# A change to a kernel

A Trainium2 kernel in Tile for eight cores. Each change is traced through the code before it is run; then its result is given, and at the end why.

## The inputs

From the reference program:

~~~python
D_MODEL = 1024
BATCH = 1
SEQ = 512
DEPTH = 2
CTX_LEN = 256
GRID_W = 64
N_MIXERS = 3
E_BRANCH = 2 * D_MODEL
MLA_HEADS = D_MODEL // 64
MLA_NOPE = 128
MLA_ROPE = 64
MLA_V = 128
MLA_WIDTH = MLA_HEADS * MLA_V
MLA_Q_RANK = D_MODEL // 4
MLA_KV_RANK = D_MODEL // 8
MLA_SPLITS = (MLA_Q_RANK, MLA_Q_RANK + MLA_KV_RANK, MLA_Q_RANK + MLA_KV_RANK + MLA_ROPE)
MLA_IN = MLA_Q_RANK + MLA_KV_RANK + MLA_ROPE + MLA_WIDTH
ROPE_BASE = 10000.0
Q_BLOCK = 128
S5_GROUP = 16
S5_GROUPS = E_BRANCH // S5_GROUP
S5_STATE = 64
S5_CHUNK = 128
DT_MIN = 0.001
DT_MAX = 0.1
CONV_WIDTH = 31
CONV_PAD = CONV_WIDTH // 2
DEEPNORM_ALPHA = (2.0 * DEPTH) ** 0.25
DEEPNORM_BETA = (8.0 * DEPTH) ** -0.25
NORM_EPS = 1e-6
kernel_name = "hybrid_mla_s5_conformer_dit_block"
~~~

The reference program's inputs, by name, type and shape, before any split over the cores:

~~~text
x: bfloat16 [1, 512, 1024]
c: bfloat16 [1, 1024]
ctx: bfloat16 [1, 256, 1024]
c_ctx: bfloat16 [1024]
w_mod: bfloat16 [2, 1024, 3072]
b_mod: bfloat16 [2, 3072]
ln_g: bfloat16 [2, 1024]
ln_b: bfloat16 [2, 1024]
mla_w_in: bfloat16 [1, 1024, 2496]
mla_q_norm: bfloat16 [1, 256]
mla_kv_norm: bfloat16 [1, 128]
mla_w_uq: bfloat16 [1, 256, 3072]
mla_w_uk: bfloat16 [1, 128, 16, 128]
mla_w_uv: bfloat16 [1, 128, 16, 128]
mla_w_out: bfloat16 [1, 2048, 1024]
s5_w_in: bfloat16 [1, 1024, 4096]
s5_lam_re: bfloat16 [1, 2, 128, 64]
s5_lam_im: bfloat16 [1, 2, 128, 64]
s5_log_dt: bfloat16 [1, 2, 128]
s5_b_re: bfloat16 [1, 2, 128, 64, 16]
s5_b_im: bfloat16 [1, 2, 128, 64, 16]
s5_c_re: bfloat16 [1, 2, 128, 16, 64]
s5_c_im: bfloat16 [1, 2, 128, 16, 64]
s5_d: bfloat16 [1, 2048]
s5_w_glu: bfloat16 [1, 2048, 4096]
s5_b_glu: bfloat16 [1, 4096]
s5_w_out: bfloat16 [1, 2048, 1024]
cv_w_in: bfloat16 [0, 1024, 6144]
cv_dw: bfloat16 [0, 31, 2048]
cv_dw_b: bfloat16 [0, 2048]
cv_ln_g: bfloat16 [0, 2048]
cv_ln_b: bfloat16 [0, 2048]
cv_w_out: bfloat16 [0, 2048, 1024]
~~~

## The kernel

This version passes the check below. Parts that the changes do not touch are left out, as marked.

~~~python
import math
import numpy as np
import concourse.bass as bass
from concourse import mybir
from concourse.masks import make_identity
BF = mybir.dt.bfloat16
F32 = mybir.dt.float32
ALU = mybir.AluOpType
AF = mybir.ActivationFunctionType
AX = mybir.AxisListType
ALL8 = ("core_a", "core_b", "hbm")
RG = [list(range(8))]
SCALE = 192.0 ** -0.5
ALPHA = 4.0 ** 0.25
EPS = 1e-6
TWO_PI = 2.0 * math.pi * (1.0 - 1e-6)
MAGIC = 1.5 * 2.0 ** 23
WARMA, WARM0, WARMB, WARMC, WARM2 = 0, 8, 4, 1, 4
PUMP_A, PUMP_O, PUMP_Q = ((1, 1, 1), (1, 1, 1), (1, 1, 1), (1, 2, 1), (1, 2, 1), (0, 0, 0)), 3, 2
def input_shard_spec():
    return {
        "x": (None, ALL8, None),
        "ctx": (None, ALL8, None),
        "w_mod": (None, None, ALL8),
        "b_mod": (None, ALL8),
        "mla_w_uq": (None, None, ALL8),
        "mla_w_uk": (None, None, ALL8, None),
        "mla_w_uv": (None, None, ALL8, None),
        "s5_lam_re": (None, None, ALL8, None),
        "s5_lam_im": (None, None, ALL8, None),
        "s5_log_dt": (None, None, ALL8),
        "s5_b_re": (None, None, ALL8, None, None),
        "s5_b_im": (None, None, ALL8, None, None),
        "s5_c_re": (None, None, ALL8, None, None),
        "s5_c_im": (None, None, ALL8, None, None),
        "s5_d": (None, ALL8),
    }
def _rope_tables():
    t = np.arange(512)
    r, c = (t // 64).astype(np.float32), (t % 64).astype(np.float32)
    inv = (np.float32(10000.0) ** (-np.arange(16, dtype=np.float32) / np.float32(16))).astype(np.float32)
    ar, ac = r[:, None] * inv, c[:, None] * inv
    ang = np.concatenate([ar, ar, ac, ac], -1).astype(np.float32)
    return np.cos(ang).astype(np.float32), np.sin(ang).astype(np.float32)
def _constants():
    cos, sin = _rope_tables()
    sgn = np.concatenate([-np.ones(16), np.ones(16), -np.ones(16), np.ones(16)]).astype(np.float32)
    kr = np.zeros((8, 96, 128), np.float32)
    for r in range(8):
        kr[r, :64, :64] = cos[64 * r:64 * r + 64]
        kr[r, :64, 64:] = sin[64 * r:64 * r + 64] * sgn
        kr[r, 64:, :64] = 1.0
    qt = np.zeros((128, 2, 64), np.float32)
    for h in range(2):
        for cs_, tab in enumerate((cos, sin)):
            qt[64 * h:64 * h + 32, cs_, 0:8] = tab[::64, 0:32].T * SCALE
            qt[64 * h + 32:64 * h + 64, cs_, :] = tab[0:64, 32:64].T * SCALE
    qt = qt.reshape(128, 128)
    ct = np.zeros((128, 48 + 48 + 17 + 16 + 128 + 32 + 128), np.float32)
    ct[:, 0:48] = np.arange(48)
    ct[:, 48:96] = 47 - np.arange(48)
    ct[:, 96:113] = np.arange(17)
    ct[:, 113:129] = (np.arange(128)[:, None] % 16) == np.arange(16)[None, :]
    ct[:, 129:257] = 0.5 * ((np.arange(128)[:, None] % 64) == (np.arange(128)[None, :] % 64))
    ct[:, 257:289] = (np.arange(128)[:, None] % 32) == np.arange(32)[None, :]
    ct[:, 289:417] = 0.25 * ((np.arange(128)[:, None] % 32) == (np.arange(128)[None, :] % 32))
    return kr, qt, ct
LIFE = dict(
    crow=0, bmrow=0, gnb=0, krtab=0, wdn=0, wm0=0, csil=0, crem=0, mmine0=0, xT=0, hf32=0, hh=0, hl=0, ssq=0, sqj=0, rst=0, qk=0,
    rt=0, snd=0, ctab=1, wrot=2, wrope=2, wuq=1, wuk=1, wT=1, wabs=2, qtab=2, wga=1, HA=1, qa=3, qf=3, qp=3, r1=2, r2=2, G=3, ckn=3, oT=3, vT=4, wuv=3,
    pe=3, pt=3, nm=3, sm=3, rs=3, gT=3, VG=4, wm1=3, cs=3, mmine1=3, wout0=4, xp=8, gtb0=4, gr0=4, sel=5, st=4, mv=4, rs0=4, h2s=5,
    lngb=5, gr1=7, us=6, U=7, Vb=6, W=6, Z=6, rta=6, rtb=6, xa0=6, xa1=6, xa2=6, xa3=6,
    X=7, Win=6, CA=7, Tt=7, Ct=6, St=6, dec=6, yg=7, ysn=8, YG0=8, YG1=8, wu=6, wg=8, wgl=8, H2=8, xrow=0, bgrow=8,
    lamr=0, ldt=0, LT=3, y17=3, f17=3, t17=3, m17=3, yk=3, tk=3, s17=3, c17=3, brawr=5, brawi=5, crwr=5, crwi=5, bt=5, drow=5,
)
LIFE.update(rta=6, W=6, Z=6, xa=6, xb=6, Vb0=6, Vb1=6, rta0=6, rta1=6, W0=6, W1=6, Z0=6, Z1=6, xa0=6, xa1=6, xb0=6, xb1=6, Vb00=6, Vb01=6, Vb10=6, Vb11=6, rtb0=6, rtb1=6, rtb2=6, rtb3=6, yg0=7, yg1=7, dI=5, mg0=1, mg1=6, hm=5, xn=5, gr0=2, uT=6, usel=6, xres=8, sel1=8, pw0=5, pw1=5, pw=5, nidb=5, lnrow=1)
LIFE.update(xlat=4, xctx=4, xpl=8, xpc=4, xnl=5, xnc=5, h2l=5, h2c=5, hml=5, hmc=5, msl=8, msc=5, stl=4, stc=4, mvl=4, mvc=4)
LIFE.update({n: 3.5 for n in ("oT", "pe", "pt", "ckn", "wuv", "nm", "sm", "rs", "gT")})
LIFE.update({n: 2 for n in ("y17", "f17", "t17", "yk", "tk", "s17", "c17", "m17")})
for _n in ("Pp", "BB", "CC", "Bbd", "px", "pa", "pb", "dcol", "Kc", "kt0", "kt1"):
    LIFE[_n] = 5
def _life(name):
    return LIFE.get(name, 3 if name.startswith("p_") else 5 if name.startswith("px") else 99)
def _top(name):
    return _life(name) >= 4 and name not in ("wout0", "wout1", "wgl", "H2", "YG0", "YG1", "OG") or name.startswith("p_")
class Arena:
    def __init__(self, pool, size):
        self.pool, self.size, self.placed, self.stage, self.rings = pool, size, [], 0, {}
    def sb(self, shape, dt, name, life=None, top=None):
        if life is None:
            life = _life(name)
        n = 1
        for d in shape[1:]:
            n *= d
        n = -(-n * (4 if dt == F32 else 2) // 32) * 32
        busy = [(o, m) for o, m, b in sorted(self.placed) if b >= self.stage]
        if _top(name) if top is None else top:
            off = self.size - n
            for o, m in sorted(busy, key=lambda e: -(e[0] + e[1])):
                if off < o + m and off + n > o:
                    off = o - n
        else:
            off = 0
            for o, m in busy:
                if off + n > o and off < o + m:
                    off = o + m
        assert 0 <= off and off + n <= self.size, (name, off, n, self.stage)
        self.placed.append((off, n, life))
        return self.pool.tile(shape, dt, name=name, offset=off)
    def tile(self, shape, dt, name, tag=None, bufs=2):
        tag = tag or name
        r = self.rings.setdefault(tag, [0, []])
        if len(r[1]) < bufs:
            r[1].append(self.sb(shape, dt, name=tag if bufs == 1 else f"{tag}{len(r[1])}", life=_life(tag), top=_top(tag)))
        t = r[1][r[0] % bufs]
        r[0] += 1
        return t
def kernel(tc, ins, outs):
    E = mybir.EngineType
    with tc.sbuf_pool(name="const", bufs=1) as cp, tc.psum_pool(name="ps", bufs=2) as ps, \
            tc.tile_pool(name="dram", bufs=1, space=bass.MemoryType.DRAM) as dr, \
            tc.manual_schedule(engines={E.PE, E.DVE, E.Activation, E.Pool, E.SP}):
        _body(tc, ins, outs, cp, ps, dr)
def _body(tc, ins, outs, cp, ps, dr):
    nc = tc.nc
    out = outs[0]
    V, S, P, T = nc.vector, nc.scalar, nc.gpsimd, nc.tensor
# ... lines 128 to 134 left out
    def psS():
        return ps.tile([128, 1024], F32, name="psS", tag="S", bufs=3)
    def psM(dt=F32):
        return ps.tile([128, 512 if dt == F32 else 1024], dt, name="psM" + ("f" if dt == F32 else "b"), tag="M")
    def after(dma, inst):
        tc.add_manual_dep(dma.ins, inst.ins.name, mybir.DependencyInfo(mybir.DependencyClass.Sync, mybir.DependencyReason.DATA), reason="load order")
        return dma
    def exchange(*pieces, stream=None):
        dsts = [b[0] for p in pieces for b in p]
        with tc.collective(replica_groups=RG, shared_outs=dsts, sems=len(pieces), stream=stream) as cc:
            incs = []
            for sem, piece in zip(cc.sems, pieces):
                inc = 0
                for dst, src, pat, kind in piece:
                    inc += cc.remote_dma_broadcast_einops(dst, src, remote_sem=sem, **{kind: pat})
                incs.append(inc)
            for sem, piece, inc in zip(cc.sems, pieces, incs):
                cc.wait_inc(sem, inc, acquire=[b[0] for b in piece])
    LD = nc.sync.dma_start
    LA = nc.scalar.dma_start
# ... lines 155 to 183 left out
    V.tensor_copy(out=idf[:], in_=idb[:])
    act_t = sb([128, 1], F32, "act_t")
    def act_table(func):
        S.activation(out=act_t[:], in_=nhalf[:], func=func)
    def warm(n, ring=None):
        w = (ring or psM)()
        for _ in range(n):
            T.matmul(w[:, 0:512], zero[:, 0:128], zero[:], start=True, stop=True)
    def rsqrt_eps(o, i, p):
        P.tensor_scalar(out=o, in0=i, scalar1=EPS, scalar2=None, op0=ALU.add)
        P.tensor_tensor(out=o, in0=o, in1=nhalf[0:p, :].to_broadcast([p, o.shape[1]]), op=ALU.pow)
    act_table(AF.Silu)
    csil = sb([16, 128], F32, "csil")
    S.activation(out=csil[:], in_=crow[:], func=AF.Silu)
# ... lines 198 to 201 left out
    V.tensor_copy(out=cs[:, 0, :], in_=pm[:, 0:16])
    V.tensor_tensor(out=crem[:, 0, :], in0=pm[:, 0:16], in1=cs[:, 0, :], op=ALU.subtract)
    V.tensor_copy(out=cs[:, 1, :], in_=crem[:, 0, :])
    V.tensor_tensor(out=cs[:, 2, :], in0=crem[:, 0, :], in1=cs[:, 1, :], op=ALU.subtract)
# ... lines 206 to 208 left out
    V.tensor_copy(out=bmT[:], in_=pmb[:, 0:6])
    box = {}
    prep = s5_prep(nc, tc, locals())
    def run(units, n=1000):
        for _ in range(min(n, len(units))):
            units.pop(0)()
    prep["raw"]()
    warm(WARMA)
    mods, mgs = {}, {}
    def mod_send(l):
        pm = psM()
        for t in range(3):
            for k in range(8):
                T.matmul(pm[:, 6 * t:6 * t + 6], wm[l][:, k, 128 * t:128 * t + 128], cs[:, :, k::8], start=(k == 0), stop=(k == 7))
        mine = sb([128, 3, 2], F32, f"mmine{l}")
        V.tensor_reduce(out=mine[:], in_=pm[:, 0:18].rearrange("p (t s c) -> p t c s", t=3, s=3), axis=AX.X, op=ALU.add)
        i = V.tensor_tensor(out=mine[:], in0=mine[:], in1=bmT[:, 3 * l:3 * l + 3].unsqueeze(2).to_broadcast([128, 3, 2]), op=ALU.add)
        m = sb([128, 24, 2], F32, f"mods{l}")
        exchange([(m[:].rearrange("p (r t) c -> p r (t c)", r=8), mine[:].rearrange("p t c -> p (t c)"), "R p f -> S p R f", "repeat")], stream="m")
        mods[l] = m
        return i
    def mod_recv(l):
        sc1 = sb([128, 8, 2], F32, f"sc1_{l}")
        V.tensor_scalar(out=sc1[:], in0=mods[l][:, 8:16, :], scalar1=1.0, scalar2=None, op0=ALU.add)
        mgs[l] = sb([128, 8, 2], BF, f"mg{l}")
        P.tensor_copy(out=mgs[l][:], in_=mods[l][:, 16:24, :])
        return mods[l], sc1
    sent = mod_send(0)
    after(LD(out=wdn[:, 4:8], in_=kpn(ins["mla_w_in"][0, 512:1024, 0:448])), box.get("gate", sent))
# ... lines 238 to 255 left out
    V.tensor_copy(out=xT[:].rearrange("p k t -> p (k t)"), in_=pxb[:, 0:768])
    prep["scan_angles"]()
    warm(WARM0)
    m0, sc0 = mod_recv(0)
    hf32 = sb([128, 8, 96], F32, "hf32")
# ... lines 261 to 268 left out
        S.activation(out=hh[:, sl, :], in_=hf32[:, sl, :], func=AF.Copy)
    for q in range(2):
        sl = slice(4 * q, 4 * q + 4)
        V.tensor_tensor(out=hl[:, sl, :], in0=hf32[:, sl, :], in1=hh[:, sl, :], op=ALU.subtract)
    HA = sb([128, 8, 768], BF, "HA")
    exchange([(HA[:, :, 0:512].rearrange("p k (r t) -> p k r t", r=8), hh[:, :, 0:64], "R p k t -> S p k R t", "repeat"),
              (HA[:, :, 512:768].rearrange("p k (r t) -> p k r t", r=8), hh[:, :, 64:96], "R p k t -> S p k R t", "repeat")], stream="h")
    prep["chunk_angles"]()
    pD = psS()
    for i, (k, hx) in enumerate([(k, hx) for hx in (hh, hl) for k in range(8)]):
        T.matmul(pD[0:96, 0:448], hx[:, k, :], wdn[:, k, :], start=(i == 0), stop=(i == 15))
# ... lines 280 to 286 left out
    V.tensor_copy(out=wrope[:].rearrange("p k (h n) -> p k h n", h=2), in_=wuq[:].rearrange("p k (h n) -> p k h n", h=2)[:, :, :, 128:192])
# ... lines 288 to 300 left out
        S.activation(out=sqj[:, 0:b - a], in_=pD[0:96, a:b], func=AF.Square, scale=(b - a) ** -0.5, accum_out=ssq[:, c:c + 1])
    for h in range(2):
        V.tensor_copy(out=wT[:, h].rearrange("p a c -> p (a c)"), in_=wtp[h][:, 0:384])
        if h == 0:
            rsqrt_eps(rst[:], ssq[:], 96)
    warm(WARMC, psS)
    pws = []
    pws_ = psS()
    for h in range(2):
        pw = pws_[:, 512 * h:512 * h + 512]
        for kt in range(2):
            T.matmul(pw[:, 128 * kt:128 * kt + 128], wT[:, h, 1 + kt, :], wT[:, h, 0, :], start=True, stop=True)
        pwv = pw[:, 0:256].rearrange("p (k c) -> p k c", k=2)
        pws.append(pwv)
    def gate_rows(l):
        mg = mgs[l]
        pg = psM(BF)
        for k in range(8):
            T.transpose(pg[0:2, 128 * k:128 * k + 128], mg[:, k, :], idb[:])
        gr = sb([2, 1024], BF, f"gr{l}")
        S.activation(out=gr[:], in_=pg[0:2, :], func=AF.Copy)
        return gr
    sel = sb([2, 96], BF, "sel")
    P.tensor_copy(out=sel[:, 0:64], in_=idb[0:2, 0:1].to_broadcast([2, 64]))
    P.tensor_copy(out=sel[:, 64:96], in_=idb[0:2, 1:2].to_broadcast([2, 32]))
    warm(WARMB)
    qk = sb([96, 512], F32, "qk")
    rt = sb([96, 2, 64], F32, "rt")
# ... lines 329 to 331 left out
    V.tensor_tensor(out=rt[:, 0, :], in0=pD[0:96, 384:448], in1=krtab[:, 0:64], op=ALU.mult)
    V.tensor_tensor(out=rt1[:, :, 0, :], in0=krp[:, :, 1, :], in1=ksn[:, :, 0, :], op=ALU.mult)
    V.tensor_tensor(out=rt1[:, :, 1, :], in0=krp[:, :, 0, :], in1=ksn[:, :, 1, :], op=ALU.mult)
    V.scalar_tensor_tensor(out=qk[:, 0:256], in0=pD[0:96, 0:256], scalar=rst[:, 0:1], in1=gnb[:, 0:256], op0=ALU.mult, op1=ALU.mult)
    V.tensor_tensor(out=qk[:, 384:512].rearrange("p (a b) -> p a b", a=2),
                    in0=rt[:, 0:1, :].to_broadcast([96, 2, 64]), in1=rt[:, 1:2, :].to_broadcast([96, 2, 64]), op=ALU.add)
    V.scalar_tensor_tensor(out=qk[:, 256:384], in0=pD[0:96, 256:384], scalar=rst[:, 1:2], in1=gnb[:, 256:384], op0=ALU.mult, op1=ALU.mult)
    pT = psM()
    snd = sb([128, 4, 2, 96], BF, "snd")
    G = sb([128, 4, 2, 768], BF, "G")
# ... lines 342 to 346 left out
        S.activation(out=snd[:, b0:b0 + 2, 0, :], in_=src, func=AF.Copy)
# ... lines 348 to 357 left out
        S.activation(out=wabs[:, h, :, 0, :], in_=pwv, func=AF.Copy, scale=SCALE)
        V.scalar_tensor_tensor(out=wabs[:, h, :, 1, :], in0=pwv, scalar=SCALE, in1=wabs[:, h, :, 0, :], op0=ALU.mult, op1=ALU.subtract)
# ... lines 360 to 379 left out
    xctx = sb([128, 256], BF, "xctx")
    for hf in range(2):
        LD(out=xlat[64 * hf:64 * hf + 64, :], in_=ins["x"][0][:, 512 * hf:512 * hf + 512])
    for q in range(4):
        LD(out=xctx[32 * q:32 * q + 32, :], in_=ins["ctx"][0][:, 256 * q:256 * q + 256])
    wuv = sb([128, 2, 128], BF, "wuv")
    LD(out=wuv[:], in_=ins["mla_w_uv"][0])
    LD(out=wm[1][:], in_=kpn(ins["w_mod"][1]))
    wout0 = sb([128, 16, 1024], BF, "wout0")
    for hf in range(8):
        LD(out=wout0[:, 2 * hf:2 * hf + 2, :], in_=kpn(ins["mla_w_out"][0, 256 * hf:256 * hf + 256, :]))
    qtab = sb([128, 2, 8, 64], F32, "qtab")
    def qtab_fill():
        for g in range(4):
            r = slice(32 * g, 32 * g + 32)
            src = (ctab[r, :, 0:8].unsqueeze(3) if g % 2 == 0 else ctab[r].unsqueeze(2)).to_broadcast([32, 2, 8, 64])
            P.tensor_copy(out=qtab[r], in_=src)
    qtab_fill()
    prep["factor"]()
    prep["scan_cos"]()
    gT = sb([128, 2, 768], BF, "gT")
    for h in range(2):
        pg = psS()
        for lo, hi in ((0, 512), (512, 768)):
            for k in range(8):
                T.matmul(pg[:, lo:hi], wga[:, k, 128 * h:128 * h + 128], HA[:, k, lo:hi], start=(k == 0), stop=(k == 7))
        S.activation(out=gT[:, h, :], in_=pg[:, 0:768], func=AF.Silu)
        if h == 0:
            prep["px"][0]()
            prep["px"][1]()
    gtb0 = sb([128, 768], BF, "gtb0")
    pg = psS()
    for hf in range(2):
        T.matmul(pg[64 * hf:64 * hf + 64, 0:512], sel[:, 0:64], gr0[:, 512 * hf:512 * hf + 512], start=True, stop=True)
    for q in range(4):
        T.matmul(pg[32 * q:32 * q + 32, 512:768], sel[:, 64:96], gr0[:, 256 * q:256 * q + 256], start=True, stop=True, tile_position=(0, 32 * q))
    act_table(AF.Exp)
    S.activation(out=gtb0[:], in_=pg[:, 0:768], func=AF.Copy)
    pb = psM(BF)
    T.transpose(pb[:, 0:16], lnrow[:], idb[0:16, 0:16])
    lnT = sb([128, 16], F32, "lnT")
    V.tensor_copy(out=lnT[:], in_=pb[:, 0:16])
    wk.stage = 2
    qa = sb([128, 2, 2, 768], BF, "qa")
    qf = sb([128, 2, 768], BF, "qf")
    qp = sb([128, 2, 512], BF, "qp")
    pq = []
    def qproj(h):
        pq.append(psS())
        for i, (wh, gh) in enumerate([(0, 0), (0, 1), (1, 0)]):
            for kt in range(2):
                for lo, hi in ((0, 512), (512, 768)):
                    T.matmul(pq[h][:, lo:hi], wabs[:, h, kt, wh, :], G[:, kt, gh, lo:hi], start=(i == 0 and kt == 0), stop=(i == 2 and kt == 1))
    def qsplit(h):
        S.activation(out=qa[:, h, 0, :], in_=pq[h][:, 0:768], func=AF.Copy)
        V.tensor_tensor(out=qa[:, h, 1, :], in0=pq[h][:, 0:768], in1=qa[:, h, 0, :], op=ALU.subtract)
    run(prep["pw"], 4)
    qproj(0)
    qsplit(0)
    prep["px"][2]()
    prep["px"][3]()
    pr = psS()
    pr2 = psM()
    for hl_ in range(2):
        for kt in range(2):
            T.matmul(pr2[:], wrot[:, 2 * kt:2 * kt + 2].rearrange("p h a b i -> p (h a b i)"), G[:, kt, hl_, 0:512],
                     start=(hl_ == 0 and kt == 0), stop=(hl_ == 1 and kt == 1))
    for hl_ in range(2):
        for kt in range(2):
            for lo, hi in ((0, 512), (512, 768)):
                T.matmul(pr[:, lo:hi], wrope[:, kt, :], G[:, kt, hl_, lo:hi], start=(hl_ == 0 and kt == 0), stop=(hl_ == 1 and kt == 1))
    qproj(1)
    ckn = sb([128, 6, 128], BF, "ckn")
    pb = psM(BF)
    for kt in range(6):
        T.transpose(pb[:, 128 * kt:128 * kt + 128], G[:, 2, 0, 128 * kt:128 * kt + 128], idb[:])
    r1 = sb([128, 512], F32, "r1")
    r2 = sb([128, 512], F32, "r2")
    V.tensor_tensor(out=r2[:], in0=pr2[:], in1=qtab[:, 1].rearrange("p a b -> p (a b)"), op=ALU.mult)
    V.tensor_tensor(out=r1[:], in0=pr[:, 0:512], in1=qtab[:, 0].rearrange("p a b -> p (a b)"), op=ALU.mult)
    V.tensor_tensor(out=r1[:], in0=r1[:], in1=r2[:], op=ALU.add)
    S.activation(out=qf[:, 0, :], in_=pr[:, 0:768], func=AF.Copy, scale=SCALE)
    S.activation(out=qp[:, 0, :], in_=r1[:], func=AF.Copy)
    V.scalar_tensor_tensor(out=qf[:, 1, :], in0=pr[:, 0:768], scalar=SCALE, in1=qf[:, 0, :], op0=ALU.mult, op1=ALU.subtract)
    V.tensor_tensor(out=qp[:, 1, :], in0=r1[:], in1=qp[:, 0, :], op=ALU.subtract)
    qsplit(1)
    S.activation(out=ckn[:].rearrange("p k c -> p (k c)"), in_=pb[:, 0:768], func=AF.Copy)
    prep["px"][4]()
    prep["px"][5]()
    wk.stage = 3
    oT = sb([128, 2, 768], BF, "oT")
    vT = sb([128, 2, 768], BF, "vT")
    VG = sb([128, 2, 8, 96], BF, "VG")
    pvs = {}
    def vproj(sl, w):
        pvs[w] = pv = psS()
        for h in range(2):
            T.matmul(pv[:, 512 * h:512 * h + w], wuv[:, h, :], oT[:, h, sl], start=True, stop=True)
    def vgate(sl, w, hs):
        V.tensor_tensor(out=vT[:, hs, sl], in0=pvs[w][:].rearrange("p (h t) -> p h t", h=2)[:, hs, 0:w], in1=gT[:, hs, sl], op=ALU.mult)
    def vsend(sl, dst):
        exchange([(VG[:, :, :, dst], vT[:, :, sl].rearrange("p h (s t) -> p h s t", s=8), "R p h S t -> S p h R t", "rearrange")], stream="v")
    LAT, CTX = slice(0, 512), slice(512, 768)
    parts = []
    for nm, m, x_, gt_, pair, tok, dst in (("l", 2, xlat, gtb0[:, 0:512], cst[:, 129:257], slice(0, 64), slice(256, 768)),
                                           ("c", 4, xctx, gtb0[:, 512:768], cst[:, 289:417], slice(64, 96), slice(0, 256))):
        n, w = 1024 // m, 128 // m
        parts.append(dict(nm=nm, m=m, n=n, w=w, x=x_, gt=gt_, pair=pair, tok=tok, dst=dst, c=len(parts), J=n // 128))
    lat, con = parts
    def project(q, k0, k1):
        n, w = q["n"], q["w"]
        if k0 == 0:
            q["po"] = psS()
        po = q["po"]
        for k in range(k0, k1):
            h, r = k // 8, k % 8
            for i in range(q["m"]):
                T.matmul(po[w * i:w * i + w, 0:n], VG[:, h, r, q["tok"]], wout0[:, 2 * r + h, n * i:n * i + n],
                         start=(k == 0), stop=(k == 15), skip_group_check=True, tile_position=(0, w * i))
    def qk_nope(t, h):
        qs, lo0 = t["qs"], t["lo"]
        for lo, hi in ((0, 512), (512, 768)):
            if lo < lo0:
                continue
            po = t["S"][h][:, lo:hi]
            T.matmul(po, qa[:, h, 0, qs], G[:, 2, 0, lo:hi], start=True, stop=False)
            T.matmul(po, qa[:, h, 0, qs], G[:, 2, 1, lo:hi], start=False, stop=False)
            T.matmul(po, qa[:, h, 1, qs], G[:, 2, 0, lo:hi], start=False, stop=False)
    def qk_rope(t):
        qs, lo0 = t["qs"], t["lo"]
        for lo, hi, qr in ((0, 512, qp), (512, 768, qf)):
            if lo < lo0:
                continue
            for i, (a, b) in enumerate(((0, 0), (0, 1), (1, 0))):
                for h in range(2):
                    hp = slice(64 * h, 64 * h + 64)
                    T.matmul(t["S"][h][:, lo:hi], qr[hp, a, qs], G[hp, 3, b, lo:hi], start=False, stop=(i == 2))
    def tmax(t):
        t["pe"] = wk.tile([128, 2, 768], BF, name="pe", tag="pe", bufs=3)
        t["nm"] = wk.tile([128, 2], F32, name="nm", tag="nm", bufs=3)
        t["sm"] = wk.tile([128, 2], F32, name="sm", tag="sm", bufs=3)
        t["rs"] = wk.tile([128, 2], F32, name="rs", tag="rs", bufs=3)
        for h in range(2):
            V.tensor_reduce(out=t["nm"][:, h:h + 1], in_=t["S"][h][:, t["lo"]:768], axis=AX.X, op=ALU.max, negate=True)
    def texp(t, h):
        S.activation(out=t["pe"][:, h, t["lo"]:768], in_=t["S"][h][:, t["lo"]:768], func=AF.Exp, bias=t["nm"][:, h:h + 1], scale=1.0,
                     accum_out=t["sm"][:, h:h + 1])
    def tnorm(t, h):
        p = t["pe"][:, h, t["lo"]:768]
        V.reciprocal(out=t["rs"][:, h:h + 1], in_=t["sm"][:, h:h + 1])
        V.tensor_scalar(out=p, in0=p, scalar1=t["rs"][:, h:h + 1], scalar2=None, op0=ALU.mult)
    def trans(t):
        lo = t["lo"]
        t["pt"] = pt = wk.tile([128, 2, 768], BF, name="pt", tag="pt", bufs=2)
        for h in range(2):
            pb = psM(BF)
            for kt in range(lo // 128, 6):
                T.transpose(pb[:, 128 * kt:128 * kt + 128], t["pe"][:, h, 128 * kt:128 * kt + 128], idb[:])
            if h == 0 and t is not tiles[5]:
                V.tensor_copy(out=pt[:, h, lo:768], in_=pb[:, lo:768])
            else:
                S.activation(out=pt[:, h, lo:768], in_=pb[:, lo:768], func=AF.Copy)
    def pv_(t):
        po = psM()
        k0 = t["lo"] // 128
        for kt in range(k0, 6):
            T.matmul(po[:, 0:256], ckn[:, kt, :], t["pt"][:, :, 128 * kt:128 * kt + 128], start=(kt == k0), stop=(kt == 5))
        S.activation(out=oT[:, :, t["qs"]], in_=po[:, 0:256].rearrange("p (h q) -> p h q", h=2), func=AF.Copy)
    tiles = [dict(qs=slice(128 * qi, 128 * qi + 128), lo=(0 if qi < 4 else 512)) for qi in range(6)]
    for i in range(7):
        cur = tiles[i] if i < 6 else None
        prv = tiles[i - 1] if 1 <= i < 7 else None
        if cur:
            cur["S"] = [psS()]
            qk_nope(cur, 0)
            if i == 0:
                prep["c_mat"]()
                run(prep["work"], PUMP_O)
            cur["S"].append(psS())
            qk_nope(cur, 1)
            run(prep["work"], PUMP_A[i][0])
        if prv:
            tnorm(prv, 0)
            tnorm(prv, 1)
        if cur:
            qk_rope(cur)
            run(prep["work"], PUMP_A[i][1])
        if 2 <= i < 7:
            pv_(tiles[i - 2])
        if cur:
            tmax(cur)
            texp(cur, 0)
            texp(cur, 1)
        if i == 3:
            prep["skip_gain"]()
        if i == 6:
            wk.stage = 3.5
            prep["taps_mm"](0)
        if prv:
            trans(prv)
        if i == 6:
            prep["taps_mm"](1)
            prep["taps_out"](0)
        if i == 0:
            mod_send(1)
        if cur:
            run(prep["work"], PUMP_A[i][2])
        if i == 0:
            prep["px"][6]()
            prep["px"][7]()
        if i == 6:
            pv_(tiles[5])
        if i == 5:
            vproj(LAT, 512)
            for h in range(2):
                vgate(LAT, 512, slice(h, h + 1))
            vsend(LAT, slice(0, 64))
    vproj(CTX, 256)
    vgate(CTX, 256, slice(0, 2))
    vsend(CTX, slice(64, 96))
    prep["taps_out"](1)
    project(lat, 0, 16)
    m1, sc1 = mod_recv(1)
    Am = sb([128, 8, 2], F32, "Am")
    Bm = sb([128, 8, 2], F32, "Bm")
    V.tensor_tensor(out=Am[:], in0=sc1[:], in1=lnT[:, 0:8].unsqueeze(2).to_broadcast([128, 8, 2]), op=ALU.mult)
    V.tensor_tensor(out=Bm[:], in0=sc1[:], in1=lnT[:, 8:16].unsqueeze(2).to_broadcast([128, 8, 2]), op=ALU.mult)
    V.tensor_tensor(out=Bm[:], in0=Bm[:], in1=m1[:, 0:8, :], op=ALU.add)
    wk.stage = 4
    wu = sb([128, 8, 256], BF, "wu")
    LD(out=wu[:], in_=kpn(ins["s5_w_in"][0, :, bass.ds(pid * 256, 256)]))
    prep["tt_load"]()
    run(prep["work"])
    H2 = sb([128, 8, 768], BF, "H2")
    def gated(q):
        q["xp"] = sb([128, q["n"]], F32, "xp" + q["nm"])
        V.tensor_tensor(out=q["xp"][:], in0=q["po"][:, 0:q["n"]], in1=q["gt"], op=ALU.mult)
    def moments(q):
        xp, mv = q["xp"], sb([128, 2], F32, "mv" + q["nm"])
        q["mv"] = mv
        V.scalar_tensor_tensor(out=xp[:], in0=q["x"][:], scalar=ALPHA, in1=xp[:], op0=ALU.mult, op1=ALU.add)
        q["st"] = st = sb([128, 6], F32, "st" + q["nm"])
        V.bn_stats(out=st[:], in_=xp[:])
    def spread(q):
        mv = q["mv"]
        V.bn_aggr(out=mv[:], in_=q["st"][:])
        V.scalar_tensor_tensor(out=mv[:, 1:2], in0=mv[:, 0:1], scalar=mv[:, 0:1], in1=mv[:, 1:2], op0=ALU.mult, op1=ALU.add)
    def pair_up(q):
        q["pst"] = psM()
        T.matmul(q["pst"][:, 0:2], q["pair"], q["mv"][:], start=True, stop=True)
    def rstd(q):
        q["ms"] = ms = sb([128, 4], F32, "ms" + q["nm"])
        V.tensor_copy(out=ms[:, 0:2], in_=q["pst"][:, 0:2])
        V.scalar_tensor_tensor(out=ms[:, 2:3], in0=ms[:, 0:1], scalar=ms[:, 0:1], in1=ms[:, 1:2], op0=ALU.mult, op1=ALU.subtract)
        V.tensor_scalar(out=ms[:, 2:3], in0=ms[:, 2:3], scalar1=-1.0, scalar2=EPS, op0=ALU.mult, op1=ALU.add)
        P.tensor_tensor(out=ms[:, 3:4], in0=ms[:, 2:3], in1=nhalf[:], op=ALU.pow)
    def normed(q):
        q["xn"] = sb([128, q["n"]], BF, "xn" + q["nm"])
        V.tensor_scalar(out=q["xn"][:], in0=q["xp"][:], scalar1=q["ms"][:, 0:1], scalar2=q["ms"][:, 3:4], op0=ALU.subtract, op1=ALU.mult)
        q["h2"] = sb([128, q["J"], q["m"], q["w"]], BF, "h2" + q["nm"])
    hpieces = []
    def modulate(q, j0):
        n, w, J, m, c = q["n"], q["w"], q["J"], q["m"], q["c"]
        kv = lambda t: t[:].rearrange("p (i j) c -> p j i c", i=m)[:, j0:j0 + 2, :, c:c + 1].to_broadcast([128, 2, m, w])
        ph = psM(BF)
        for j in range(2):
            T.transpose(ph[:, 128 * j:128 * j + 128], q["xn"][:, 128 * (j0 + j):128 * (j0 + j) + 128], idb[:])
        phv = ph[:, 0:256].rearrange("p (j i t) -> p j i t", j=2, i=m)
        if j0 == 0:
            hm = sb([128, 2, m, w], F32, "hm" + q["nm"])
            V.tensor_tensor(out=hm[:], in0=phv, in1=kv(Am), op=ALU.mult)
            V.tensor_tensor(out=q["h2"][:, 0:2], in0=hm[:], in1=kv(Bm), op=ALU.add)
        else:
            for j in range(2):
                for i in range(m):
                    k = J * i + j0 + j
                    S.activation(out=q["h2"][:, j0 + j, i, :], in_=phv[:, j, i, :], func=AF.Identity, scale=Am[:, k, c:c + 1], bias=Bm[:, k, c:c + 1])
        dst = H2[:, m * j0:m * j0 + 2 * m, q["dst"]]
        hpieces.append([(dst.rearrange("p k (r t) -> p k r t", r=8), q["h2"][:, j0:j0 + 2].rearrange("p j i t -> p (j i) t"), "R p k t -> S p k R t", "repeat")])
    project(con, 0, 16)
    gated(lat)
    moments(lat)
    spread(lat)
    pair_up(lat)
    run(prep["win_p"], 2)
    gated(con)
    rstd(lat)
    moments(con)
    normed(lat)
    spread(con)
    pair_up(con)
    rstd(con)
    modulate(lat, 0)
    modulate(lat, 2)
    normed(con)
    modulate(con, 0)
    exchange(*hpieces, stream="g")
    xpl, msl = lat["xp"], lat["ms"]
    run(prep["win_p"], PUMP_Q)
    warm(WARM2)
    wk.stage = 5
    wg = sb([128, 8, 256], BF, "wg")
    wgl = sb([128, 16, 512], BF, "wgl")
    bgrow = sb([4, 128], BF, "bgrow")
    lnh = sb([128, 4, 512], BF, "lnh")
    for l in range(2):
        for i, nm in enumerate(("ln_g", "ln_b")):
            for h in range(2):
                LD(out=lnh[64 * h:64 * h + 64, 2 * l + i, :], in_=ins[nm][l:l + 1, 512 * h:512 * h + 512].to_broadcast([64, 512]))
    LD(out=bgrow[0:2, :], in_=ins["s5_b_glu"][0, bass.ds(pid * 256, 256)].rearrange("(k p) -> k p", p=128))
    LD(out=bgrow[2:4, :], in_=ins["s5_b_glu"][0, bass.ds(pid * 256 + 2048, 256)].rearrange("(k p) -> k p", p=128))
    LD(out=wg[:], in_=kpn(ins["s5_w_in"][0, :, bass.ds(pid * 256 + 2048, 256)]))
    for q in range(4):
        rows = slice(512 * q, 512 * q + 512)
        LD(out=wgl[:, 4 * q:4 * q + 4, 0:256], in_=kpn(ins["s5_w_glu"][0, rows, bass.ds(pid * 256, 256)]))
        LD(out=wgl[:, 4 * q:4 * q + 4, 256:512], in_=kpn(ins["s5_w_glu"][0, rows, bass.ds(pid * 256 + 2048, 256)]))
    wk.stage = 5
    usel = sb([128, 2, 1152], BF, "usel")
    P.memset(usel[:], 0.0)
    for w in range(2):
        P.tensor_copy(out=usel[:, w, :].rearrange("p (s x) -> p s x", x=144)[:, :, 0:16], in_=cst[:, 257 + 16 * w:273 + 16 * w].unsqueeze(1).to_broadcast([128, 8, 16]))
    sel1 = sb([2, 128], BF, "sel1")
    P.tensor_copy(out=sel1[:], in_=idb[0:2, 0:1].to_broadcast([2, 128]))
    wk.stage = 6
    s5_main(nc, tc, locals(), box)
def s5_prep(nc, tc, L):
    V, S, P, T = nc.vector, nc.scalar, nc.gpsimd, nc.tensor
    sb, wk, psM, psS = L["sb"], L["wk"], L["psM"], L["psS"]
    idb, cst, lamr, ldt, box = (L[k] for k in ("idb", "cst", "lamr", "ldt", "box"))
    LD, dr = L["LD"], L["dr"]
    act_table = L["act_table"]
    g = {}
    def w1(shape, dt, name):
        return wk.tile(shape, dt, name=name, tag=name, bufs=1)
    def n16(nm):
        g[nm] = w1([128, 16], F32, "p_" + nm)
        return g[nm]
    tt_ = lambda o, a, b, op: P.tensor_tensor(out=o, in0=a, in1=b, op=op)
    vt_ = lambda o, a, b, op: V.tensor_tensor(out=o, in0=a, in1=b, op=op)
    def reduce_turns(o, y, t):
        V.tensor_scalar(out=t, in0=y, scalar1=MAGIC, scalar2=MAGIC, op0=ALU.add, op1=ALU.subtract)
        V.tensor_tensor(out=o, in0=y, in1=t, op=ALU.subtract)
    def raw():
        P.tensor_copy(out=lamr[64:96, :], in_=ldt[64:96, :].to_broadcast([32, 64]))
        act_table(AF.Exp)
        pb = psM(BF)
        for h in range(2):
            T.transpose(pb[64 * h:64 * h + 64, 0:96], lamr[:], idb[0:96, 0:96])
        g["LT"] = LT = w1([128, 3, 16], F32, "LT")
        for h in range(2):
            src = pb[64 * h:64 * h + 64, 0:96].rearrange("p (a q r j) -> p a q r j", q=4, r=2, j=2)[:, :, :, h, :]
            V.tensor_copy(out=LT[64 * h:64 * h + 64].rearrange("p c (d q j) -> p (c d) q j", d=2, q=4), in_=src)
        lr, dt, da, tt, f, tmp = (n16(s) for s in ("lr", "dt", "da", "tt", "f", "t1"))
        V.tensor_scalar(out=lr[:], in0=LT[:, 0, :], scalar1=-1e-4, scalar2=None, op0=ALU.min)
        S.activation(out=dt[:], in_=LT[:, 2, :], func=AF.Exp)
    def scan_angles():
        LT, lr, dt, da, tt, f, tmp = (g[k] for k in ("LT", "lr", "dt", "da", "tt", "f", "t1"))
        tt_(da[:], lr[:], dt[:], ALU.mult)
        V.scalar_tensor_tensor(out=tt[:], in0=LT[:, 1, :], scalar=1.0 / (2.0 * math.pi), in1=dt[:], op0=ALU.mult, op1=ALU.mult)
# ... lines 739 to 743 left out
        S.activation(out=th[:], in_=da[:], func=AF.Tanh, scale=0.5)
        S.activation(out=ea[:], in_=da[:], func=AF.Exp)
        P.tensor_tensor(out=m17[:], in0=da[:].unsqueeze(2).to_broadcast([128, 16, 17]), in1=j17, op=ALU.mult)
        P.tensor_tensor(out=y17[:], in0=f[:].unsqueeze(2).to_broadcast([128, 16, 17]), in1=j17, op=ALU.mult)
        S.activation(out=m17[:], in_=m17[:], func=AF.Exp)
        act_table(AF.Silu)
        S.activation(out=sn[:], in_=f[:], func=AF.Sin, scale=TWO_PI)
        S.activation(out=sh2[:], in_=f[:], func=AF.Sin, scale=TWO_PI / 2)
# ... lines 752 to 759 left out
        S.activation(out=s17[:], in_=f17[:], func=AF.Sin, scale=TWO_PI)
        S.activation(out=c17[:], in_=f17[:], func=AF.Sin, scale=TWO_PI / 2)
# ... lines 762 to 773 left out
        S.activation(out=St[:, :, 0].rearrange("p d (g k) -> p d g k", k=48), in_=yk[:].rearrange("p (d g) k -> p d g k", d=2), func=AF.Sin, scale=TWO_PI)
        S.activation(out=St[:, :, 1].rearrange("p d (g k) -> p d g k", k=48), in_=yk[:].rearrange("p (d g) k -> p d g k", d=2), func=AF.Sin, scale=-TWO_PI)
        S.activation(out=tk[:], in_=yk[:], func=AF.Sin, scale=TWO_PI / 2)
        V.tensor_tensor(out=c17[:], in0=c17[:], in1=c17[:], op=ALU.mult)
        V.tensor_scalar(out=c17[:], in0=c17[:], scalar1=-2.0, scalar2=1.0, op0=ALU.mult, op1=ALU.add)
        g["Pp"] = Pp = w1([128, 2, 16, 17], BF, "Pp")
        V.tensor_tensor(out=Pp[:, 0], in0=m17[:], in1=c17[:], op=ALU.mult)
        V.tensor_tensor(out=Pp[:, 1], in0=m17[:], in1=s17[:], op=ALU.mult)
# ... lines 782 to 787 left out
        V.scalar_tensor_tensor(out=em1[:], in0=ea[:], scalar=1.0, in1=th[:], op0=ALU.add, op1=ALU.mult)
        V.tensor_scalar(out=cs[:], in0=sh2[:], scalar1=-2.0, scalar2=1.0, op0=ALU.mult, op1=ALU.add)
        V.tensor_tensor(out=nre[:], in0=em1[:], in1=cs[:], op=ALU.mult)
        V.scalar_tensor_tensor(out=nre[:], in0=sh2[:], scalar=-2.0, in1=nre[:], op0=ALU.mult, op1=ALU.add)
        V.reciprocal(out=den[:], in_=den[:])
    def factor():
# ... lines 794 to 810 left out
        for ri, (a1, a2, op) in enumerate((("r", "i", ALU.subtract), ("i", "r", ALU.add))):
# ... lines 812 to 814 left out
            for h in range(2):
                P.tensor_copy(out=Bbd[64 * h:64 * h + 64, ri, :, h, :], in_=BB[64 * h:64 * h + 64, ri])
    def scan_cos():
        tk = g["tk"]
        P.tensor_tensor(out=tk[:], in0=tk[:], in1=tk[:], op=ALU.mult)
        P.tensor_scalar(out=box["Ct"][:].rearrange("p d (g k) -> p (d g) k", k=48), in0=tk[:], scalar1=-2.0, scalar2=1.0, op0=ALU.mult, op1=ALU.add)
# ... lines 821 to 832 left out
        V.tensor_scalar(out=CC[:, 2, :], in0=CC[:, 0, :], scalar1=-1.0, scalar2=None, op0=ALU.mult)
    Px = {}
    blocks = [(d, hg) for hg in range(2) for d in range(2)]
    def powers_wide(d, hg, a):
        def f():
            t = w1([128, 4, 17, 16], BF, f"px{d}{hg}{a}")
            g0 = 8 * d + 4 * hg
            S.activation(out=t[:], in_=g["Pp"][:, a, g0:g0 + 4, :].unsqueeze(3).to_broadcast([128, 4, 17, 16]), func=AF.Copy)
            Px.setdefault((d, hg), []).append(t)
        return f
    px = [powers_wide(d, hg, a) for d, hg in blocks for a in range(2)]
    def ca_first(d, hg, ri, c):
        def f():
            if "CA" not in box:
                box["CA"] = sb([128, 2, 2, 8, 17, 16], BF, "CA")
            CC = g["CC"]
            cb = CC[:, c, 128 * d + 64 * hg:128 * d + 64 * hg + 64].rearrange("p (g o) -> p g o", g=4).unsqueeze(2).to_broadcast([128, 4, 17, 16])
            g["ta"] = wk.tile([128, 4, 17, 16], BF, name="pa", tag="pa", bufs=3)
            V.tensor_tensor(out=g["ta"][:], in0=Px[d, hg][0][:], in1=cb, op=ALU.mult)
        return f
    def ca_second(d, hg, ri, c):
        def f():
            CC, ta = g["CC"], g["ta"]
            cb = CC[:, c, 128 * d + 64 * hg:128 * d + 64 * hg + 64].rearrange("p (g o) -> p g o", g=4).unsqueeze(2).to_broadcast([128, 4, 17, 16])
            tb = wk.tile([128, 4, 17, 16], BF, name="pb", tag="pb", bufs=3)
            V.tensor_tensor(out=tb[:], in0=Px[d, hg][1][:], in1=cb, op=ALU.mult)
            for h2 in range(2):
                g2 = slice(2 * h2, 2 * h2 + 2)
                P.tensor_tensor(out=box["CA"][:, d, ri, 4 * hg + 2 * h2:4 * hg + 2 * h2 + 2], in0=ta[:, g2], in1=tb[:, g2], op=ALU.add)
        return f
    ca = []
    for d, hg in blocks:
        for ri, (c1, c2) in enumerate(((0, 1), (1, 2))):
            ca += [ca_first(d, hg, ri, c1), ca_second(d, hg, ri, c2)]
    def skip_gain():
        drow = box["drow"]
        pb = psM(BF)
        T.transpose(pb[:, 0:2], drow[:], idb[0:2, 0:2])
        dcol = w1([128, 2], F32, "dcol")
        V.tensor_copy(out=dcol[:], in_=pb[:, 0:2])
        g["dI"] = w1([128, 2, 16], F32, "dI")
        for j in range(2):
            V.tensor_scalar(out=g["dI"][:, j, :], in0=cst[:, 113:129], scalar1=dcol[:, j:j + 1], scalar2=None, op0=ALU.mult)
        g["Kc"] = w1([128, 2, 31, 16], BF, "Kc")
        g["kd"] = dr.tile([8, 2, 16, 496], BF, name="kd")
    def taps_mm(j0):
        CA, Bbd = box["CA"], g["Bbd"]
        g["pk", j0] = pk = psS()
        for d in range(2):
            for ri in range(2):
                for q in range(4):
                    gp = 2 * q + j0
                    T.matmul(pk[32 * q:32 * q + 32, 256 * d:256 * d + 256],
                             Bbd[:, ri, 8 * d + gp].rearrange("p a i -> p (a i)"),
                             CA[:, d, ri, gp, 0:16, :].rearrange("p t o -> p (t o)"),
                             start=(ri == 0), stop=(ri == 1), tile_position=(0, 32 * q))
    def taps_out(j0):
        dI, Kc, kd, pk = g["dI"], g["Kc"], g["kd"], g["pk", j0]
        k0 = pk[:, 0:256].rearrange("p (l o) -> p l o", o=16)
        k1 = pk[:, 256:512].rearrange("p (l o) -> p l o", o=16)
        S.activation(out=Kc[:, j0, 16:31, :], in_=k0[:, 1:16, :], func=AF.Copy)
        S.activation(out=Kc[:, j0, 14::-1, :], in_=k1[:, 1:16, :], func=AF.Copy)
        kt = w1([128, 2, 16], F32, f"kt{j0}")
        S.activation(out=kt[:], in_=pk[:, 0:512].rearrange("p (d l o) -> p d l o", d=2, o=16)[:, :, 0, :], func=AF.Copy)
        P.tensor_tensor(out=kt[:, 0, :], in0=kt[:, 0, :], in1=dI[:, j0, :], op=ALU.add)
        P.tensor_tensor(out=Kc[:, j0, 15, :], in0=kt[:, 0, :], in1=kt[:, 1, :], op=ALU.add)
        LD(out=kd[:, j0], in_=Kc[:, j0].rearrange("p l o -> p (l o)"))
    def tt_load():
        kd = g["kd"]
        box["Tt"] = Tt = sb([128, 2, 16, 256], BF, "Tt")
        kv = kd[:].rearrange("q j i w -> i (q j) w")
        for tau in range(16):
            s, sbk = tau % 8, tau // 8
            w0 = 16 * (15 - tau)
            LD(out=Tt[16 * s:16 * s + 16, sbk], in_=kv[:, :, w0:w0 + 256])
    win_v, win_p = [], []
    def win_unit(d, hg, ri):
        a1, a2 = (0, 1) if ri == 0 else (1, 0)
        key = (d, hg, ri)
        def prod(i, a):
            def f(E=V):
                if "Win" not in box:
                    box["Win"] = sb([128, 2, 2, 2, 8, 128], BF, "Win")
                    g["nidb"] = w1([128, 128], BF, "nidb")
                    V.tensor_scalar(out=g["nidb"][:], in0=idb[:], scalar1=-1.0, scalar2=None, op0=ALU.mult)
                BB = g["BB"]
                px = Px[d, hg][i]
                px = px[:, :, 15::-1, :] if d == 0 else px[:, :, 0:16, :]
                t = wk.tile([128, 4, 16, 16], BF, name=f"pw{i}", tag=f"pw{i}", bufs=8)
                g[key, i] = t
                E.tensor_tensor(out=t[:], in0=px, in1=BB[:, a, 8 * d + 4 * hg:8 * d + 4 * hg + 4, :].unsqueeze(2).to_broadcast([128, 4, 16, 16]), op=ALU.mult)
            return f
        def comb():
            def f(E=S):
                ta, tb = g[key, 0], g[key, 1]
                pw = psS()
                for sbk in range(2):
                    for q in range(4):
                        o = 512 * sbk + 128 * q
                        for t_, i_ in ((ta, idb), (tb, g["nidb"] if ri == 0 else idb)):
                            T.matmul(pw[:, o:o + 128], t_[:, q, 8 * sbk:8 * sbk + 8, :].rearrange("p s i -> p (s i)"), i_[:],
                                     start=(t_ is ta), stop=(t_ is tb))
                dst = box["Win"][:, d, ri, :, 4 * hg:4 * hg + 4].rearrange("p s g c -> p s (g c)")
                src = pw[:].rearrange("p (s x) -> p s x", s=2)
                if E is V:
                    V.tensor_copy(out=dst, in_=src)
                else:
                    S.activation(out=dst, in_=src, func=AF.Copy)
            return f
        win_v.extend([prod(0, a1), prod(1, a2)])
        win_p.append(comb())
    for d, hg in blocks:
        for ri in range(2):
            win_unit(d, hg, ri)
    on = lambda f, E: lambda: f(E)
    work = ca[0:8] + [on(f, P) for f in win_v[4:6]] + win_v[6:8] + ca[8:16] + win_v[8:16]
    pw = win_v[0:4]
    return dict(px=px, raw=raw, scan_angles=scan_angles, chunk_angles=chunk_angles, skip_gain=skip_gain, powers=powers, factor=factor, c_mat=c_mat, taps_mm=taps_mm, taps_out=taps_out,
                work=work, pw=pw, win_p=win_p, tt_load=tt_load, scan_cos=scan_cos)
def s5_main(nc, tc, L, pr):
    V, S, P, T = nc.vector, nc.scalar, nc.gpsimd, nc.tensor
    sb, wk, psM, psS = L["sb"], L["wk"], L["psM"], L["psS"]
    idb, idf, cst, H2, wu, wg, wgl, bgrow = (L[k] for k in ("idb", "idf", "cst", "H2", "wu", "wg", "wgl", "bgrow"))
    xres, msl, gate_rows, sel1, lnh, out, warm, act_table, nhalf = (L[k] for k in ("xpl", "msl", "gate_rows", "sel1", "lnh", "out", "warm", "act_table", "nhalf"))
    exchange, LD, after, ins, usel = (L[k] for k in ("exchange", "LD", "after", "ins", "usel"))
    Win, CA, Tt, Ct, St, dec = (pr[k] for k in ("Win", "CA", "Tt", "Ct", "St", "dec"))
    uT = sb([128, 2, 768], BF, "uT")
    U = sb([128, 16, 128], BF, "U")
    pus = [psM() for _ in range(2)]
    combs = L["prep"]["win_p"]
    for ks in (range(0, 4), range(4, 8)):
        for b in range(2):
            for k in ks:
                T.matmul(pus[b][:], wu[:, 4 * (k % 2) + k // 2, 128 * b:128 * b + 128], H2[:, k, 256:768], start=(k == 0), stop=(k == 7))
        combs.pop(0)(S)
    pc = psS()
    for b in range(2):
        for k in range(8):
            T.matmul(pc[:, 256 * b:256 * b + 256], wu[:, 2 * (k % 4) + k // 4, 128 * b:128 * b + 128], H2[:, k, 0:256], start=(k == 0), stop=(k == 7))
    arrived = S.activation(out=uT[:, 0, 256:768], in_=pus[0][:], func=AF.Copy)
    V.tensor_copy(out=uT[:, 1, 256:768], in_=pus[1][:])
    S.activation(out=uT[:, :, 0:256], in_=pc[:, 0:512].rearrange("p (b t) -> p b t", b=2), func=AF.Copy)
    combs.pop(0)(V)
    combs.pop(0)(S)
    wout1 = [sb([128, 4, 1024], BF, f"wout1{q}", top=False) for q in range(4)]
    for hf in range(8):
        t = LD(out=wout1[hf // 2][:, 2 * (hf % 2):2 * (hf % 2) + 2, :], in_=ins["s5_w_out"][0, 256 * hf:256 * hf + 256, :].rearrange("(k p) n -> p k n", p=128))
        if hf == 0:
            after(t, arrived)
    pU2 = [psS(), psS()]
    pU = [pU2[i][:, 512 * j:512 * j + 512] for i in range(2) for j in range(2)]
    def select(b):
        for w in range(2):
            for s in range(8):
                for r in range(4):
                    rows = slice(32 * r, 32 * r + 32)
                    T.matmul(pU[r][:, 192 * b + 96 * w:192 * b + 96 * w + 96], usel[rows, w, 128 * s:128 * s + 128], uT[rows, b, s::8],
                             start=(s == 0), stop=(s == 7), tile_position=(32 * r, 0))
        for r in range(4):
            dst = U[:].rearrange("p (b r w) m -> p b r w m", b=2, r=4)[:, b, r, :, 0:96]
            src = pU[r][:, 192 * b:192 * b + 192].rearrange("p (w m) -> p w m", w=2)
            if r < 2 and b == 0:
                V.tensor_copy(out=dst, in_=src)
            else:
                S.activation(out=dst, in_=src, func=AF.Copy)
        P.tensor_copy(out=U[:, 8 * b:8 * b + 8, 96:128], in_=U[:, 8 * b:8 * b + 8, 0:32])
    def gidx(gp, par):
        return 4 * (gp // 2) + 2 * par + (gp % 2)
    X = sb([128, 2, 2, 8, 32], BF, "X")
    Vbs = {}
    def inputs(h):
        for d in range(2):
            if d == 0:
                Vbs[h] = sb([128, 2, 2, 192], BF, f"Vb{h}")
            pv = psM()
            for ri in range(2):
                for gp in range(4 * h, 4 * h + 4):
                    for sbk in range(2):
                        for par in range(2):
                            off = 32 * d + sbk
                            o = 192 * ri + 48 * (gp - 4 * h)
                            T.matmul(pv[64 * par:64 * par + 64, o:o + 48], Win[:, d, ri, sbk, gp, 64 * par:64 * par + 64],
                                     U[:, gidx(gp, par), off:off + 95:2], start=(sbk == 0), stop=(sbk == 1))
            S.activation(out=Vbs[h][:, d].rearrange("p r k -> p (r k)"), in_=pv[:, 0:384], func=AF.Copy)
    select(0)
    inputs(0)
    select(1)
    inputs(1)
    act_table(AF.Gelu_apprx_tanh)
    gr1 = gate_rows(1)
    ths, gqs, pYs = [], [], []
    def gate(b):
        pg = psS()
        for k in range(8):
            T.matmul(pg[:, 0:512], wg[:, 4 * (k % 2) + k // 2, 128 * b:128 * b + 128], H2[:, k, 256:768], start=(k == 0), stop=(k == 7))
        th = wk.tile([128, 512], BF, name="gth", tag="gth", bufs=2)
        gq = wk.tile([128, 512], BF, name="gq", tag="gq", bufs=2)
        S.activation(out=th[:], in_=pg[:, 0:512], func=AF.Tanh, scale=0.5)
        S.activation(out=gq[:], in_=pg[:, 0:512], func=AF.Copy, scale=0.25)
        ths.append(th)
        gqs.append(gq)
    def toeplitz(h):
        pY = psM()
# ... lines 1036 to 1045 left out
    def rotate(h, E):
        rot[h] = sb([128, 2, 2, 192], BF, f"rtb{h}")
        E.tensor_tensor(out=rot[h][:], in0=Vbs[h][:, :, ::-1, :], in1=St[:, :, :, 192 * h:192 * h + 192], op=ALU.mult)
    def scan(h):
        cols = slice(192 * h, 192 * h + 192)
        r = lambda nm: wk.tile([128, 2, 2, 192], BF, name=nm, tag=nm, bufs=1)
        a0, W, Z = r("rta"), r("W"), r("Z")
        x0, x1 = (wk.tile([128, 2, 2, 4, 32], BF, name=nm, tag=nm, bufs=1) for nm in ("xa", "xb"))
        V.tensor_tensor(out=a0[:], in0=Vbs[h][:], in1=Ct[:, :, cols].unsqueeze(2).to_broadcast([128, 2, 2, 192]), op=ALU.mult)
        V.tensor_tensor(out=W[:], in0=a0[:], in1=rot[h][:], op=ALU.add)
# ... lines 1056 to 1085 left out
    YG = [sb([128, 8, 512], BF, f"YG{h}") for h in range(2)]
    def send(h):
        V.transpose(out=ysn[:, h, :].rearrange("p (n t) -> p t n", t=16), in_=ygs[h][:].rearrange("p t j o -> p t (j o)"))
# ... lines 1089 to 1099 left out
    exchange(*[[(YG[h][:, :, a:b], ysn[:, h, a:b], "R p c -> S p R c", "repeat")] for h, a, b in ((0, 0, 128), (0, 128, 512), (1, 0, 512))], stream="y")
    pg1 = psS()
    for hf in range(2):
        T.matmul(pg1[:, 512 * hf:512 * hf + 512], sel1[:], gr1[:, 512 * hf:512 * hf + 512], start=True, stop=True)
# ... lines 1104 to 1122 left out
    for k in range(16):
        (P if k in (3, 7) else V).tensor_tensor(out=wout1[k // 4][:, k % 4, :], in0=wout1[k // 4][:, k % 4, :], in1=gtb1[:], op=ALU.mult)
    pza, pzb, pzc, pzd = psS(), psS(), psS(), psM()
    z = sb([128, 2, 512], BF, "z")
    ZG = sb([128, 2, 8, 64], BF, "ZG")
    def zcols(m, lo, hi):
        if m == 3:
            return pzd[:, lo:hi] if hi <= 256 else pza[:, 512 + lo - 256:512 + hi - 256]
        return (pza, pzb, pzc)[m][:, lo:hi]
    def glu(m, Tt_, lo, hi, **kw):
        for r in range(8):
            T.matmul(zcols(m, lo, hi), wgl[:, 2 * r + Tt_, 128 * m:128 * m + 128], YG[Tt_][:, r, lo:hi],
                     start=(Tt_ == 0 and r == 0 and (lo == 0 or (m == 3 and lo == 256))), stop=(Tt_ == 1 and r == 7), skip_group_check=True)
# ... lines 1136 to 1141 left out
    for b in range(2):
        th = wk.tile([128, 512], BF, name="zth", tag="zth", bufs=2)
        za = wk.tile([128, 512], BF, name="za", tag="za", bufs=2)
# ... lines 1145 to 1175 left out
    OG = sb([128, 8, 512], BF, "OG")
# ... lines 1177 to 1188 left out
~~~

## The check

Each version is built for the chip and then run in the instruction-level simulator with its race detector on. The run must end, and the outputs must be finite and agree with the reference within bounds. A version can fail by a data race, a semaphore race, a deadlock, NaN or inf, wrong values, a read of memory that it has not written, or a refusal by the build. The simulator fills memory that was never written with NaN and refuses most reads of bytes that still belong to an earlier tile. Tile gives a tile its slot at its first write; tiles of one tag take their slots in the order in which the code first writes them, while other ready work may be reordered; a deadlock over slots is found when the kernel is built.

## Change 1, to the kernel above

~~~diff
--- before.py
+++ after.py
@@ -16,7 +16,7 @@
 TWO_PI = 2.0 * math.pi * (1.0 - 1e-6)
 MAGIC = 1.5 * 2.0 ** 23
 WARMA, WARM0, WARMB, WARMC, WARM2 = 0, 8, 4, 1, 4
-PUMP_A, PUMP_O, PUMP_Q = ((1, 1, 1), (1, 1, 1), (1, 1, 1), (1, 2, 1), (1, 2, 1), (0, 0, 0)), 3, 2
+PUMP_A, PUMP_O, PUMP_Q = ((0, 1, 2), (1, 1, 2), (1, 1, 1), (1, 2, 1), (1, 2, 1), (0, 0, 0)), 1, 2
 def input_shard_spec():
     return {
         "x": (None, ALL8, None),
@@ -436,8 +436,6 @@
     run(prep["pw"], 4)
     qproj(0)
     qsplit(0)
-    prep["px"][2]()
-    prep["px"][3]()
     pr = psS()
     pr2 = psM()
     for hl_ in range(2):
@@ -464,8 +462,8 @@
     V.tensor_tensor(out=qp[:, 1, :], in0=r1[:], in1=qp[:, 0, :], op=ALU.subtract)
     qsplit(1)
     S.activation(out=ckn[:].rearrange("p k c -> p (k c)"), in_=pb[:, 0:768], func=AF.Copy)
-    prep["px"][4]()
-    prep["px"][5]()
+    prep["px"][2]()
+    prep["px"][3]()
     wk.stage = 3
     oT = sb([128, 2, 768], BF, "oT")
     vT = sb([128, 2, 768], BF, "vT")
@@ -584,9 +582,9 @@
             mod_send(1)
         if cur:
             run(prep["work"], PUMP_A[i][2])
-        if i == 0:
-            prep["px"][6]()
-            prep["px"][7]()
+        if i < 2:
+            prep["px"][2 * i + 4]()
+            prep["px"][2 * i + 5]()
         if i == 6:
             pv_(tiles[5])
         if i == 5:
~~~

### Trace

1. The hunks, in order.
   - `PUMP_A, PUMP_O`: new counts of `prep["work"]` units popped in the attention loop. They touch `pa`, `pb`, `pw0`, `pw1`, `CA`.
   - `px[2]`, `px[3]` leave the spot after `qsplit(0)`.
   - After the `ckn` copy, `px[4]`, `px[5]` are replaced by `px[2]`, `px[3]`.
   - In the loop, `if i == 0` with `px[6]`, `px[7]` becomes `if i < 2` with `px[2*i+4]`, `px[2*i+5]`.
   No shape, semaphore or PSUM tag changes.

2. The units. `blocks` is `for hg ... for d`, giving (d,hg) = (0,0), (1,0), (0,1), (1,1). `px[0:2]` fill `Px[0,0]`, `px[2:4]` `Px[1,0]`, `px[4:6]` `Px[0,1]`, `px[6:8]` `Px[1,1]`. `ca` holds four units per block: `ca[0:4]`, `[4:8]`, `[8:12]`, `[12:16]`. `win_v` also holds four per block. `work` is `ca[0:8]`, `win_v[4:6]` on P, `win_v[6:8]`, `ca[8:16]`, `win_v[8:16]`: 8+2+2+8+8 = 28 units. All `ca` units lie in the first 20.

3. Is each `Px` filled before its first use? `run(prep["pw"], 4)` uses `win_v[0:4]`, block (0,0), and `px[0]`, `px[1]` run in the `gT` loop. `px[2]`, `px[3]` now run before the attention loop. With the new counts, i=0 pops 1 (`PUMP_O`) + 0 + 1 + 2 = 4: `ca[0:4]`, only `Px[0,0]`. Then `px[4]`, `px[5]` run. i=1 pops 1+1+2 = 4: `ca[4:8]`, `Px[1,0]`, filled. Then `px[6]`, `px[7]` run. i=2 pops 3: `win_v[4:7]`, block (1,0). `ca[8]` first appears at i=3, after `Px[0,1]`. `Px.setdefault(...).append(t)` keeps a=0 before a=1. This suspicion closes: no key is missing and no px tile is read early.

4. Operands of the moved px copies. `S.activation(out=t[:], in_=g["Pp"]..., func=AF.Copy)` is the same SBUF to SBUF instruction on the same engine. `Copy` is in every table set by the Trainium skill's ScalarE page, so its place between `Exp` activations costs no wrong table. `Pp` has life 5, so its bytes are still reserved at stage 3. Legal.

5. Rings. `pa` and `pb` have three slots; `ca_first` leaves `g["ta"]` and the next unit, `ca_second`, takes it. Splitting a pair over two pumps is harmless, since no other unit sets `g["ta"]`. `pw0` and `pw1` rotate through 8 slots; their order in the code is unaltered. Placement of px tiles alters, as `px[4:8]` now come after `CA` is placed, but the arena size is left out and the total cannot be formed.

6. Is every `CA` quarter written before `taps_mm`? Running totals after the change: i=0: 4. i=1: 8. i=2: 1+1+1, 11. i=3: 1+2+1, 15. i=4: 1+2+1, 19. i=5: (0,0,0), 19. At i=6 `cur` is None, so nothing pops. Before the change: 3+3 = 6, 9, 12, 16, 20, 20: exactly all `ca` units. The new schedule is one short.

7. Which unit is missing? Popping 19 runs 8 `ca`, 4 `win_v`, then `ca[8]` to `ca[14]`. The twentieth, `ca[15]`, is `ca_second(1, 1, 1, 2)`. Its two Pool adds write `CA[:, 1, 1, 4:6]` and `CA[:, 1, 1, 6:8]`. Its partner `ca[14]` has only made `ta`. No other printed line writes those groups; `c_mat` is partly left out, but `CA` is first created by `ca_first`, after `c_mat` has run at i=0.

8. Who reads them? At i=6 `prep["taps_mm"](0)` runs `T.matmul(pk[...], Bbd[...], CA[:, d, ri, gp, 0:16, :]...)` with `gp = 2 * q + j0`. With d=1, ri=1, q=2, gp=4; q=3, gp=6. `taps_mm(1)` reads gp=5 and 7. All four are unwritten. The next pop is `run(prep["work"])` after `wk.stage = 4`, later in the code than both. Can Tile move `ca[15]` ahead? No: the matmul precedes the write in the code, so the tracked dependence is a write after read, which keeps the write behind.

9. What do the bytes hold? `CA` owns 17408 bytes per partition; the missing part is the last 4·17·16·2 = 2176. They are either never written, hence NaN, or left from an earlier tile at that offset, which the simulator refuses. Either way the matmul reads memory that its tile has not written. If the run went on, NaN would pass through `pk`, `Kc`, `kd` and `Tt`.

10. Weighing. The px moves are in order (step 3). The pump total of 19 against 20 is certain on every schedule, and is met first at `taps_mm(0)`. The forecast is a read of unwritten `CA` bytes; NaN is the second possible label.

Verdict before the run: it reads memory that it has not written, or goes out of bounds (chance of passing: 3 in 100).

### Result

The version read memory that it had not written, or went out of bounds.

~~~text
concourse.bass_interp.WorkerFailure: Worker process crashed during simulation: 1 (exit code 1), 2 (exit code 1), 3 (exit code 1), 5 (exit code 1), 6 (exit code 1), 7 (exit code 1), 8 (exit code 1)
Worker 1 raised RuntimeError: Attempt to read data for sbuf tensor CA_672 (id: 119) accessed memory that's uninitialized
(The other workers' errors are in this exception's `raised`, and on stderr.)
~~~

## Trying a fix

Steps 6 to 8 found this fault: the message's `CA_672` (id 119) is the tile `CA`, read by `taps_mm` while `ca[15]` is still queued. A repair can supply the twentieth pop; the third count at i=2 does so after every px copy, keeping the new, later start.

~~~diff
--- before.py
+++ after.py
@@ -17,5 +17,5 @@
 MAGIC = 1.5 * 2.0 ** 23
 WARMA, WARM0, WARMB, WARMC, WARM2 = 0, 8, 4, 1, 4
-PUMP_A, PUMP_O, PUMP_Q = ((0, 1, 2), (1, 1, 2), (1, 1, 1), (1, 2, 1), (1, 2, 1), (0, 0, 0)), 1, 2
+PUMP_A, PUMP_O, PUMP_Q = ((0, 1, 2), (1, 1, 2), (1, 1, 2), (1, 2, 1), (1, 2, 1), (0, 0, 0)), 1, 2
 def input_shard_spec():
     return {
~~~

The totals become 4, 8, 12, 16 and 20, so `ca[15]` precedes `taps_mm(0)`. The extra pop at i=2 is `win_v[7]`, whose `Px[1,0]` is filled; `ca[8]` still starts at i=3. No arena placement changes order against the build that reached simulation, so no new space risk appears. What remains is a later fault that the early stop hid, which the unchanged data flow makes unlikely. Chance of passing: 94 in 100.

The patched version passed the check.

The run confirms that 20 pops put `ca[15]` ahead of `taps_mm(0)` and that no other fault appears; the patched version was not run on a chip. The patch cures the fault. It keeps the px moves and the smaller pumps at i=0. It gives up the later places that change 1 gave to `win_v[7]` and the `ca` units behind it: `win_v[7]` runs at i=2 again, and `ca[8]` to `ca[15]` are popped where the kernel before the change popped them. By the code, `PUMP_O` = 2 would also reach 20; no run tested that.

## Why change 1 failed

The rule, for a matmul like the one in `taps_mm`: each part of a tile that it reads must be written earlier in the code than that read. `taps_mm` reads all of the first 16 powers of `CA`, so all 16 `ca` units have to be popped before it, and the last of them is the twentieth unit of `work`. Before the change the pops reached exactly 20, with none to spare. A chip would be harmed too: the matmul would take whatever those bytes held into `pk`, `Kc` and `kd`, and the later write cannot mend them.

The trace in hindsight. The forecast was right. Steps 6 to 8 decided it, and they hold. Recounted, the 28 units, the 17408 bytes of `CA` and the missing 2176 bytes all hold. One reason in step 5 is false as worded: every `ca_first` unit sets `g["ta"]`. A split pair is safe because its two units stand next to each other in `work`, with no other `ca_first` between them.

The result settles step 9's doubt: the bytes were refused at the read as uninitialized, so NaN never travelled on. Step 5 left the arena total open because its size is not printed; the run got past the build. Step 7 noted the partly left-out `c_mat`, but closed it by the printed creation of `CA` in `ca_first`. The patched version, with the px moves kept, bears out step 3.

To carry over. When a change alters how many units of a work list are popped per trip, or their order in that list, add up the pops before each consumer and compare the total with the position of the last unit it needs.
